# A change to a kernel

A Trainium2 kernel in raw Bass. Each change is traced through the code before it is run; then its result is given, and at the end why.

## The inputs

From the reference program:

~~~python
D_MODEL = 2048
BATCH = 1
SEQ = 256
DEPTH = 2
CHUNK = 64
N_MIXERS = 2
N_ATTN_LAYERS = (DEPTH + 1) // 2
N_GLA_LAYERS = DEPTH // 2
DIFF_HEAD_DIM = 128
DIFF_HEADS = D_MODEL // (2 * DIFF_HEAD_DIM)
Q_BLOCK = 128
GLA_HEADS = 4
GLA_KEY_DIM = D_MODEL // 2
GLA_VAL_DIM = D_MODEL
GLA_DK = GLA_KEY_DIM // GLA_HEADS
GLA_DV = GLA_VAL_DIM // GLA_HEADS
GLA_GATE_RANK = 16
GLA_GATE_TAU = 16.0
D_FF = 4 * D_MODEL
DN_ALPHA = (2.0 * DEPTH) ** 0.25
DN_BETA = (8.0 * DEPTH) ** -0.25
LN_EPS = 1e-5
RMS_EPS = 1e-6
kernel_name = "hybrid_diffattn_gla_deepnorm_encoder"
_drawn_inputs = setup_inputs
def setup_inputs(seed: int = 0) -> dict:
    key = jax.random.key(seed)
    ks = jax.random.split(key, 20)
    D = D_MODEL
    NA, NG = N_ATTN_LAYERS, N_GLA_LAYERS
    def nrm(k, shape, scale):
        return jax.random.normal(k, shape, jnp.float32) * scale
    x = nrm(ks[0], (BATCH, SEQ, D), 1.0)
    qk_cols = 4 * DIFF_HEADS * DIFF_HEAD_DIM
    v_cols = 2 * DIFF_HEADS * DIFF_HEAD_DIM
    attn_w_qkv = jnp.concatenate(
        [nrm(ks[1], (NA, D, qk_cols), D ** -0.5),
         nrm(ks[2], (NA, D, v_cols), D ** -0.5 * DN_BETA)], axis=-1)
    attn_w_o = nrm(ks[3], (NA, v_cols, D), v_cols ** -0.5 * DN_BETA)
    attn_lambda = nrm(ks[4], (NA, 4, DIFF_HEAD_DIM), 0.1)
    attn_subln = 1.0 + nrm(ks[5], (NA, 2 * DIFF_HEAD_DIM), 0.01)
    gla_w_in = jnp.concatenate(
        [nrm(ks[6], (NG, D, 2 * GLA_KEY_DIM), D ** -0.5),
         nrm(ks[7], (NG, D, GLA_VAL_DIM), D ** -0.5 * DN_BETA),
         nrm(ks[8], (NG, D, GLA_VAL_DIM), D ** -0.5),
         nrm(ks[9], (NG, D, GLA_GATE_RANK), D ** -0.5)], axis=-1)
    gla_w_gk2 = nrm(ks[10], (NG, GLA_GATE_RANK, GLA_KEY_DIM), GLA_GATE_RANK ** -0.5)
    gla_b_gk = nrm(ks[11], (NG, GLA_KEY_DIM), 0.01)
    gla_norm = 1.0 + nrm(ks[12], (NG, GLA_DV), 0.01)
    gla_w_o = nrm(ks[13], (NG, GLA_VAL_DIM, D), GLA_VAL_DIM ** -0.5 * DN_BETA)
    mlp_w1 = nrm(ks[14], (DEPTH, D, D_FF), D ** -0.5 * DN_BETA)
    mlp_w2 = nrm(ks[15], (DEPTH, D_FF, D), D_FF ** -0.5 * DN_BETA)
    ln_g = 1.0 + nrm(ks[16], (DEPTH, 2, D), 0.01)
    ln_b = nrm(ks[17], (DEPTH, 2, D), 0.01)
    return {"x": x,
            "attn_w_qkv": attn_w_qkv, "attn_w_o": attn_w_o,
            "attn_lambda": attn_lambda, "attn_subln": attn_subln,
            "gla_w_in": gla_w_in, "gla_w_gk2": gla_w_gk2, "gla_b_gk": gla_b_gk,
            "gla_norm": gla_norm, "gla_w_o": gla_w_o,
            "mlp_w1": mlp_w1, "mlp_w2": mlp_w2,
            "ln_g": ln_g, "ln_b": ln_b}
def setup_inputs(seed=0):
    import zlib
    import numpy as np
    out = dict(_drawn_inputs(seed))
    spreads = {}
    factors = {'attn_subln': 8.0, 'gla_b_gk': 8.0, 'gla_norm': 8.0, 'ln_g': 2.692, 'ln_b': 2.732}
    for name, (base, spread) in spreads.items():
        noise = np.random.default_rng([zlib.crc32(name.encode()), seed]).standard_normal(out[name].shape)
        drawn = base * np.exp(spread * noise) if base else spread * noise
        out[name] = __import__('jax').numpy.asarray(drawn.astype(out[name].dtype))
    for name, factor in factors.items():
        out[name] = (out[name] * factor).astype(out[name].dtype)
    return out
~~~

## The kernel

This version passes the check below. Parts that the changes do not touch are left out, as marked.

~~~python
import math
from contextlib import ExitStack
import concourse.bass as bass
from concourse import mybir
F32 = mybir.dt.float32
F32R = mybir.dt.float32r
ALU = mybir.AluOpType
ACT = mybir.ActivationFunctionType
P = 128
D = 2048
SEQ = 256
TB = SEQ // P
KT = D // P
COLS = 512
TILES = 4
KPT = KT // TILES
QUARTERS = D // COLS
DEPTH = 2
FF = 4 * D
CHUNKS = FF // D
# ... lines 21 to 28 left out
KEY = D // 2
DK = KEY // GLA_HEADS
DKT = DK // P
DV = D // GLA_HEADS
# ... lines 33 to 39 left out
G_MLP = [G_WO + QUARTERS, 0]
G_GLA = G_MLP[0] + 8 * CHUNKS
G_VR = G_GLA + 4
G_GWO = G_VR + 2 * GLA_HEADS
G_MLP[1] = G_GWO + QUARTERS
COLS_MLP = [2 * PAIRS, 2 * PAIRS + 4 * CHUNKS + 4]
COLS_GLA = 2 * PAIRS + 4 * CHUNKS
RES_MLP = [QUARTERS, 2 * QUARTERS + 4 * CHUNKS]
RES_GWO = QUARTERS + 4 * CHUNKS
ROWS_WO = PAIRS
ROWS_MLP = [ROWS_WO + QUARTERS, 0]
ROWS_VR = ROWS_MLP[0] + 4 * CHUNKS
# ... lines 52 to 57 stand in the diff
    with ctx:
        def sb(name, shape, dt=F32):
            return ctx.enter_context(nc.sbuf_tensor(name, shape, dt))
        def sem(name):
# ... lines 62 to 68 stand in the diff
        f_at = nc.sbuf_base
        F_hold = sb("F_hold", [P, f_bytes // 4])
        F = nc.alloc_sbuf_tensor_at("F", [P, KT, 2, SEQ], F32R, offset=f_at)
        G = nc.alloc_sbuf_tensor_at("G", [P, GLA_HEADS, DKT, 4, SEQ], F32, offset=f_at)
        G_QD, G_KI, G_D, G_R = range(4)
        wz_hi = sb("wz_hi", [P, KT, RANK], F32R)
        wz_lo = sb("wz_lo", [P, KT, RANK], F32R)
        work = sb("work", [P, 7168])
        ident = sb("ident", [P, P])
        b_gk = sb("b_gk", [P, KEY // P])
        ln_stats = sb("ln_stats", [P, TB, QUARTERS, 6])
        ln_mean_var = sb("ln_mean_var", [P, TB, 2])
        ln_rstd = sb("ln_rstd", [P, TB, 2])
        minus_half = sb("minus_half", [P, 2])
        row_max = sb("row_max", [P, 4])
        neg_max = sb("neg_max", [P, 4])
        row_sum = sb("row_sum", [P, 4])
        inv_sum = sb("inv_sum", [P, 4])
        neg_lam_inv = sb("neg_lam_inv", [P, 2])
        lam_parts = sb("lam_parts", [P, 4])
        neg_lam = sb("neg_lam", [P, 1])
        sq_sum = sb("sq_sum", [P, 2, 2])
        rms_rstd = sb("rms_rstd", [P, 2, 2, 2])
        chunk_decay = sb("chunk_decay", [P, GLA_HEADS * DKT, 2])
        def part(at, *dims):
            n = math.prod(dims)
# ... lines 95 to 100 left out
        ln_gb = part(0, 2, D)
# ... lines 102 to 105 left out
        v_rows = part(2048, TB, COLS)
# ... lines 107 to 132 left out
        ps = ctx.enter_context(nc.psum_tensor("ps", [P, 8, COLS], F32))
        x_loaded = [sem(f"x_loaded{q}") for q in range(QUARTERS)]
        raw_full = [sem(f"raw_full{j}") for j in range(TILES)]
        small_loaded = sem("small_loaded")
        gb_loaded = sem("gb_loaded")
        gk2_loaded = sem("gk2_loaded")
        gain_loaded = sem("gain_loaded")
        out_stored = sem("out_stored")
        consts_ready = sem("consts_ready")
# ... lines 142 to 147 stand in the diff
        res_added = sem("res_added")
        ln_dve = sem("ln_dve")
        ln_var = sem("ln_var")
        ln_pow = sem("ln_pow")
        ln_quarter = sem("ln_quarter")
        ln_turned = sem("ln_turned")
        x_hi = sem("x_hi")
        x_lo = sem("x_lo")
        res_scaled = sem("res_scaled")
# ... lines 157 to 213 left out
        w_1 = [mlp_w1[m].rearrange("(t p) n -> p t n", p=P) for m in range(DEPTH)]
# ... lines 215 to 219 left out
        def place(L, i):
            return (i % TB, i // TB) if L == 0 else (i // QUARTERS, i % QUARTERS)
        block = ctx.enter_context(nc.Block())
        @block.sync
        def _(sp):
            def load_group(g, w, col, row=0):
                for j in range(TILES):
                    sp.wait_ge(lo_ready, 4 * g + j - 3)
                    sp.dma_start(raw[:, j], w[:, bass.ds(row + KPT * j, KPT), bass.ds(col, COLS)]
                                 ).then_inc(raw_full[j], 16)
            for q in range(QUARTERS):
                c = slice(q * COLS, (q + 1) * COLS)
                for t in range(TB):
                    sp.dma_start(res[:, t, c], x_rows[:, t, c]).then_inc(x_loaded[q], 16)
                sp.dma_start(raw[:, q], w_qkv[:, KPT * q:KPT * (q + 1), 0:COLS]).then_inc(raw_full[q], 16)
            load_group(1, w_qkv, D)
            with sp.Fori(0, PAIRS - 1) as c:
                load_group(3 * c + 2, w_qkv, 2 * D + COLS * c)
                load_group(3 * c + 3, w_qkv, COLS * c + COLS)
                load_group(3 * c + 4, w_qkv, COLS * c + (D + COLS))
            load_group(3 * PAIRS - 1, w_qkv, 2 * D + COLS * (PAIRS - 1))
            with sp.Fori(0, QUARTERS) as q:
                load_group(q + G_WO, w_o, COLS * q)
            def load_mlp(m):
                with sp.Fori(0, CHUNKS) as ch:
                    with sp.Fori(0, QUARTERS) as q:
                        load_group(8 * ch + q + G_MLP[m], w_1[m], D * ch + COLS * q)
                    with sp.Fori(0, QUARTERS) as q:
                        load_group(8 * ch + q + (G_MLP[m] + 4), w_2[m], COLS * q, KT * ch)
            load_mlp(0)
            with sp.Fori(0, 4) as q:
                load_group(q + G_GLA, w_in, COLS * q)
            with sp.Fori(0, GLA_HEADS) as h:
                load_group(2 * h + G_VR, w_in, COLS * h + 2 * KEY)
                load_group(2 * h + (G_VR + 1), w_in, COLS * h + (2 * KEY + D))
            with sp.Fori(0, QUARTERS) as q:
                load_group(q + G_GWO, w_go, COLS * q)
            load_mlp(1)
            for i in range(TB * QUARTERS):
                t, q = place(4, i)
                c = slice(q * COLS, (q + 1) * COLS)
                sp.wait_ge(ln_quarter, 8 * 3 + i + 1)
                sp.dma_start(out_rows[:, t, c], res[:, t, c]).then_inc(out_stored, 16)
            sp.wait_ge(out_stored, 16 * TB * QUARTERS)
        @block.gpsimd
        def _(pool):
            def load_gb(layer, i):
                for n, src in enumerate((ln_g, ln_b)):
                    pool.dma_start(ln_gb[:, n, :], src[layer, i].partition_broadcast(P)).then_inc(gb_loaded, 16)
            def scale_residual(L):
                for i in range(TB * QUARTERS):
                    t, q = place(L, i)
# ... lines 272 to 277 stand in the diff
                    pool.tensor_tensor(ln_rstd[:, t, 1:2], ln_rstd[:, t, 0:1], minus_half[:, 0:1],
                                       ALU.pow).then_inc(ln_pow, 1)
            def rms_power(n, hp):
                pool.wait_ge(ms_ready, n + 1)
                pool.tensor_tensor(rms_rstd[:, hp, 1, :], rms_rstd[:, hp, 0, :], minus_half[:, :],
                                   ALU.pow).then_inc(rms_pow, 1)
            def gla_power(h):
                pool.wait_ge(gms_ready, h + 1)
# ... lines 286 to 300 left out
            pool.dma_start(wz_raw, w_in[:, :, 2 * KEY + 2 * D:]).then_inc(small_loaded, 16)
            scale_residual(0)
            with pool.Fori(0, PAIRS) as c:
                rms_power(2 * c, 0)
                rms_power(2 * c + 1, 1)
            pool.wait_ge(o_turned, HEADS)
            load_gb(0, 0)
            ln_powers(1)
# ... lines 309 to 314 stand in the diff
            pool.dma_start(w_gk2[0:RANK, :], gla_w_gk2[0]).then_inc(gk2_loaded, 16)
            sm = scan_mask.rearrange("p (c t) -> p c t", t=CHUNK)
            pool.memset(scan_mask, 1.0).then_inc(consts_ready, 1)
            pool.wait_ge(consts_ready, 7)
            pool.memset(sm[:, :, 0:1], 0.0).then_inc(consts_ready, 1)
            def stage_keys(h):
                if not isinstance(h, int) or h:
                    pool.wait_ge(pairs_done, h)
                pool.tensor_copy(part(0, 2048), G[:, bass.ds(h, 1)].rearrange("p h a b c -> p (h a b c)")
                                 ).then_inc(keys_staged, 1)
            def mask_pairs(h):
                pool.wait_ge(pairs_copied, h + 1)
                pool.sem_inc(pairs_seen, 1)
# ... lines 328 to 338 left out
            with pool.Fori(0, GLA_HEADS - 1) as h:
                mask_pairs(h)
                stage_keys(h + 1)
                gla_power(h)
                gain_r(h)
            mask_pairs(GLA_HEADS - 1)
            gla_power(GLA_HEADS - 1)
            gain_r(GLA_HEADS - 1)
            pool.wait_ge(go_turned, 2 * GLA_HEADS)
            load_gb(1, 0)
            ln_powers(3)
# ... lines 350 to 355 stand in the diff
            def mm(o, w, m, start, stop):
                return pe.matmul(o, w, m, start=start, stop=stop)
            def rows_pass(g, t, acts, after=None):
                acc = ps[:, 4 * t, :]
                for j in range(TILES):
                    if t == 0:
                        pe.wait_ge(lo_ready, 4 * g + j + 1)
                    for k in range(KPT):
                        a = 4 * j + k
                        first, last = a == 0, a == KT - 1
                        mm(acc, acts[:, a, 0, blk(t)], hi[:, j, k, :], first, False)
                        mm(acc, acts[:, a, 0, blk(t)], lo[:, j, k, :], False, False)
                        m = mm(acc, acts[:, a, 1, blk(t)], hi[:, j, k, :], False, last)
                    if t == 1:
                        m.then_inc(w_used, 1)
                    elif j == TILES - 1:
                        m.then_inc(first_block_done, 1)
                    if after and (t, j) in after:
                        after[t, j]()
            def rows_late(g, acts, ready, bank_free, after=None):
                for t, tiles in ((0, (0, 1, 2)), (1, (0, 1, 2)), (0, (3,)), (1, (3,))):
                    for j in tiles:
                        if j == 0:
                            pe.wait_ge(*bank_free[t])
                        if t == 0:
                            pe.wait_ge(lo_ready, 4 * g + j + 1)
                            pe.wait_ge(*ready(j))
                        acc = ps[:, 4 * t, :]
                        for k in range(KPT):
                            a = 4 * j + k
                            mm(acc, acts[:, a, 0, blk(t)], hi[:, j, k, :], a == 0, False)
                            mm(acc, acts[:, a, 0, blk(t)], lo[:, j, k, :], False, False)
                            m = mm(acc, acts[:, a, 1, blk(t)], hi[:, j, k, :], False, a == KT - 1)
                        if t == 1:
                            m.then_inc(w_used, 1)
                        elif j == TILES - 1:
# ... lines 392 to 400 stand in the diff
                        for i in range(4):
                            acc = ps[:, 4 * par + i, :]
                            if first:
                                mm(acc, hi[:, j, k, blk(i)], acts[:, a, :, :], True, False)
                            m = mm(acc[:, 0:SEQ], lo[:, j, k, blk(i)], acts[:, a, 0, :], False, False)
                            if not first:
                                m = mm(acc, hi[:, j, k, blk(i)], acts[:, a, :, :], False, last)
                        if k == KPT - 1:
                            m.then_inc(w_used, 1)
                        if after and (j, k) in after:
                            after[j, k]()
            def turn_quarter(L, i):
# ... lines 413 to 419 left out
                for b in range(QUARTERS):
                    m = pe.transpose(ps[:, LN_BANKS[i % 3], blk(b)], res[:, t, blk(4 * q + b)], ident[:, :])
                m.then_inc(ln_turned, 1)
            def cols_by_block(g, L, after=None):
                turn = {(0, 1, 3): 4, (0, 3, 0): 5, (1, 0, 1): 6, (1, 1, 1): 7}
                for t in range(TB):
                    for j in range(TILES):
                        if t == 0:
                            pe.wait_ge(hi_ready, 4 * g + j + 1)
                        else:
                            pe.wait_ge(lo_ready, 4 * g + j + 1)
                        pe.wait_ge(x_lo, 8 * L + QUARTERS * t + j + 1)
                        for k in range(KPT):
                            a = 4 * j + k
                            for i in range(4):
                                acc = ps[:, i, :].rearrange("p (s t) -> p s t", s=2)
                                m = mm(acc[:, :, blk(t)], hi[:, j, k, blk(i)], X[:, a, :, blk(t)], t == 0 and a == 0, False)
                                if t:
                                    m = mm(acc[:, 0, :], lo[:, j, k, blk(i)], X[:, a, 0, :], False, a == KT - 1)
                            if t == 1 and k == KPT - 1:
# ... lines 440 to 442 left out
                            if after and (t, j, k) in after:
                                after[t, j, k]()
            def first_group():
                turn = {(0, 0): 2, (0, 1): 3, (1, 0): 4, (1, 1): 5, (2, 0): 6, (2, 1): 7}
                for j in range(TILES):
                    pe.wait_ge(hi_ready, j + 1)
                    pe.wait_ge(x_lo, 2 * j + 2)
                    for k in range(KPT):
                        a = 4 * j + k
                        for i in range(4):
                            mm(ps[:, i, :], hi[:, j, k, blk(i)], X[:, a, :, :], a == 0, False)
                        if (j, k) in turn:
                            turn_quarter(0, turn[j, k])
                    pe.wait_ge(lo_ready, j + 1)
                    for k in range(KPT):
                        a = 4 * j + k
                        for i in range(4):
                            m = mm(ps[:, i, 0:SEQ], lo[:, j, k, blk(i)], X[:, a, 0, :], False, a == KT - 1)
# ... lines 461 to 495 left out
            def v_group(g, c):
                pe.wait_ge(halves_added, 4 * c + 2)
                rows_pass(g, 0, X, {(0, 1): lambda: scores(2 * c, 0, c)})
                pe.wait_ge(halves_added, 4 * c + 4)
                rows_pass(g, 1, X, {(1, 0): lambda: scores(2 * c + 1, 1, c), (1, 1): lambda: turn_mixed(2 * c, 0)})
            first_group()
            pe.wait_ge(x_lo, 8)
            cols_group(1, 1, X)
            with pe.Fori(0, PAIRS - 1) as c:
# ... lines 505 to 508 left out
                cols_group(3 * c + 3, 0, X, {
# ... lines 510 to 514 left out
                cols_group(3 * c + 4, 1, X)
# ... lines 516 to 521 left out
            def out_groups(g0, r0, n, acts):
                with pe.Fori(0, n) as q:
                    pe.wait_ge(res_added, 2 * q + (2 * r0 - 1))
                    rows_pass(q + g0, 0, acts)
                    pe.wait_ge(res_added, 2 * q + 2 * r0)
                    rows_pass(q + g0, 1, acts)
            def last_out_group(g, r, acts, L):
                pe.wait_ge(res_added, 2 * r - 1)
                rows_pass(g, 0, acts)
                pe.wait_ge(res_added, 2 * r)
                if L == 4:
                    rows_pass(g, 1, acts)
                    return
                rows_pass(g, 1, acts, {(1, 1): lambda: (turn_quarter(L, 0), turn_quarter(L, 1)),
# ... lines 536 to 564 stand in the diff
                        rows_pass(8 * ch + q + (g0 + 5), 0, F)
# ... lines 566 to 573 stand in the diff
            mlp(0, 1)
            def gate_inputs():
                pe.wait_ge(x_lo, 24)
                pe.wait_ge(res_added, 2 * RES_GWO)
                z = ps[0:RANK, 4, :]
                for a in range(KT):
                    if a == 0:
                        mm(z, wz_hi[:, a, :], X[:, a, :, :], True, False)
                    m = mm(z[:, 0:SEQ], wz_lo[:, a, :], X[:, a, 0, :], False, False)
                    if a:
                        m = mm(z, wz_hi[:, a, :], X[:, a, :, :], False, a == KT - 1)
# ... lines 585 to 595 left out
            cols_group(G_GLA + 1, 1, X)
            pe.wait_ge(halves_added, 2 * COLS_GLA + 2)
            cols_group(G_GLA + 2, 0, X)
            pe.wait_ge(halves_added, 2 * COLS_GLA + 4)
            cols_group(G_GLA + 3, 1, X)
# ... lines 601 to 620 left out
            def r_group(h):
                pe.wait_ge(v_copied, 2 * h + (2 * PAIRS + 1))
                rows_pass(2 * h + (G_VR + 1), 0, X, {(0, 0): lambda: key_pairs(h), (0, 3): lambda: weigh_gla(h)})
                pe.wait_ge(v_copied, 2 * h + (2 * PAIRS + 2))
                rows_pass(2 * h + (G_VR + 1), 1, X)
            pe.wait_ge(halves_added, 2 * COLS_GLA + 6)
            rows_pass(G_VR, 0, X)
            pe.wait_ge(halves_added, 2 * COLS_GLA + 8)
            rows_pass(G_VR, 1, X)
            with pe.Fori(0, GLA_HEADS - 1) as h:
                r_group(h)
                pe.wait_ge(r_gated, 2 * h + 1)
                rows_pass(2 * h + (G_VR + 2), 0, X, {(0, 3): lambda: turn_gla(h, 0)})
                pe.wait_ge(r_gated, 2 * h + 2)
                rows_pass(2 * h + (G_VR + 2), 1, X, {(1, 0): lambda: turn_gla(h, 1)})
# ... lines 636 to 639 left out
            out_groups(G_GWO + 1, RES_GWO + 1, QUARTERS - 2, F)
# ... lines 641 to 643 left out
        def _(act):
            def split_hi(g, j):
                act.wait_ge(raw_full[j], 16 * g + 16)
                if not isinstance(g, int) or g:
                    act.wait_ge(w_used, 4 * g + j - 3)
                act.activation(hi[:, j], raw[:, j], ACT.Copy).then_inc(hi_ready, 1)
            def split_some(g, n):
                for j in range(n):
                    split_hi(g, j)
            def split_all(g):
                split_some(g, TILES)
            def copy_halves(g, n, par, dst, slots=2, scale=1.0):
                act.wait_ge(w_used, 4 * g + 4)
                for s in range(2):
# ... lines 658 to 662 left out
                    b = 4 * par + 2 * s
                    d = dst if slots == 1 else dst[:, s]
                    act.activation(d, ps[:, b:b + 2, SEQ:], ACT.Copy, scale=scale).then_inc(half_copied, 1)
            def x_hi_quarter(L, i):
                t, q = place(L, i)
                act.wait_ge(ln_turned, 8 * L + i + 1)
                act.activation(X[:, 4 * q:4 * q + 4, 0, blk(t)],
                               ps[:, LN_BANKS[i % 3], :].rearrange("p (b t) -> p b t", t=P),
                               ACT.Copy).then_inc(x_hi, 1)
            for i in range(TB * QUARTERS):
                x_hi_quarter(0, i)
                if i % 2:
                    split_hi(0, i // 2)
            def exps(n, hp):
                act.wait_ge(neg_max_ready, n + 1)
                for s in range(2):
                    for t, (a, b) in enumerate(((0, P), (P, 384))):
# ... lines 680 to 682 left out
            def copy_mixedT(n, hp):
                act.wait_ge(mixed_turned, n + 1)
                act.activation(mixedT[:, hp, :], ps[:, 3 + 4 * hp, 0:384], ACT.Copy).then_inc(mixedT_ready, 1)
# ... lines 686 to 690 left out
            def o_hi_head(n, hp):
                act.wait_ge(o_turned, n + 1)
                act.activation(F[:, bass.ds(2 * n, 2), 0, :],
                               ps[:, 7 - 2 * hp, :].rearrange("p (e t) -> p e t", e=2), ACT.Copy).then_inc(o_hi, 1)
            def copy_v(k, bank_done, dst):
                act.wait_ge(*bank_done)
                act.activation(dst, ps[:, 4 * k, :], ACT.Copy).then_inc(v_copied, 1)
            def v_window(g, c):
                exps(2 * c, 0)
                copy_v(0, (first_block_done, c + 1), v_rows[:, 0, :])
                split_hi(g + 1, 0)
                exps(2 * c + 1, 1)
                copy_mixedT(2 * c, 0)
                split_hi(g + 1, 1)
                copy_v(1, (w_used, 4 * g + 4), v_rows[:, 1, :])
                split_hi(g + 1, 2)
                split_hi(g + 1, 3)
            split_some(1, 3)
            copy_halves(0, 0, 0, qk_half, 1, Q_SCALE)
            act.wait_ge(small_loaded, 64)
            act.activation(wz_hi[:, :, :], wz_raw, ACT.Copy).then_inc(wz_hi_ready, 1)
            act.wait_ge(lam_dots, 2)
            act.activation(lam_parts[:, 2:4], lam_parts[:, 0:2], ACT.Exp).then_inc(lam_exps, 1)
            split_hi(1, 3)
            split_some(2, 3)
            copy_halves(1, 1, 1, qk_half, 1)
            split_hi(2, 3)
            with act.Fori(0, PAIRS - 1) as c:
                v_window(3 * c + 2, c)
                g = 3 * c + 3
                split_hi(g + 1, 0)
                copy_mixedT(2 * c + 1, 1)
                squares(2 * c, 0)
                split_hi(g + 1, 1)
                squares(2 * c + 1, 1)
                split_hi(g + 1, 2)
# ... lines 727 to 729 left out
                split_hi(g + 1, 3)
                split_some(g + 2, 3)
                copy_halves(g + 1, 2 * c + 3, 1, qk_half, 1)
                split_hi(g + 2, 3)
# ... lines 734 to 739 left out
            split_hi(G_WO + 1, 0)
            o_hi_head(2 * c + 1, 1)
            for j in range(1, TILES):
                split_hi(G_WO + 1, j)
            with act.Fori(0, 2) as q:
                split_all(q + (G_WO + 2))
            def ln_window(g, L):
                if L == 4:
                    return
                split_hi(g + 1, 0)
                split_hi(g + 1, 1)
                x_hi_quarter(L, 0)
                x_hi_quarter(L, 1)
                split_hi(g + 1, 2)
                x_hi_quarter(L, 2)
                x_hi_quarter(L, 3)
                split_hi(g + 1, 3)
# ... lines 757 to 783 stand in the diff
            mlp(0, 1)
            split_hi(G_GLA + 1, 0)
            split_hi(G_GLA + 1, 1)
            act.wait_ge(z_done, 1)
            act.activation(z_half[0:RANK, :], ps[0:RANK, 4, SEQ:], ACT.Copy).then_inc(z_half_copied, 1)
            split_hi(G_GLA + 1, 2)
            act.wait_ge(gk_done, 1)
            for i in range(KEY // P):
                a = act.activation(gate[:, i, :], ps[:, 4 + i // 2, (i % 2) * SEQ:(i % 2 + 1) * SEQ],
# ... lines 793 to 797 left out
            act.activation(gk_tmp, gk_tmp, ACT.Exp, scale=-1.0).then_inc(gk_act, 1)
            act.wait_ge(gk_act, 3)
            act.activation(gk_tmp, gk_tmp, ACT.Ln, bias=1.0).then_inc(gk_act, 1)
            split_hi(G_GLA + 1, 3)
            act.wait_ge(scanned, 8)
            Gf = G[:, :, :, :, :].rearrange("p h e k t -> p (h e) k t")
            act.activation(Gf[:, :, G_QD, :], cum, ACT.Exp, scale=1.0 / TAU).then_inc(decays_ready, 1)
            copy_halves(G_GLA, COLS_GLA, 0, gla_half)
            split_some(G_GLA + 2, 3)
            act.activation(Gf[:, :, G_KI, :], cum, ACT.Exp, scale=-1.0 / TAU).then_inc(decays_ready, 1)
            act.wait_ge(to_last_ready, 1)
            act.activation(Gf[:, :, G_D, :].rearrange("p i (b c t) -> p i b c t", b=2, c=2)[:, :, :, 0, :],
                           to_last[:, :, 0::2, :], ACT.Exp, scale=1.0 / TAU).then_inc(decays_ready, 1)
            act.activation(Gf[:, :, G_R, CHUNK:P], to_last[:, :, 1, :], ACT.Exp, scale=1.0 / TAU
                           ).then_inc(decays_ready, 1)
            act.activation(chunk_decay[:, :, :],
                           cum.rearrange("p i (c t) -> p i c t", t=CHUNK)[:, :, 1:3, CHUNK - 1],
                           ACT.Exp, scale=1.0 / TAU).then_inc(decays_ready, 1)
            for u in range(1, 4):
                if u > 1:
                    split_some(G_GLA + 1 + u, 3)
                copy_halves(G_GLA + u, COLS_GLA + u, u % 2, gla_half)
                split_hi(G_GLA + 1 + u, 3)
            def o_hi_gla(h, t):
                act.wait_ge(go_turned, 2 * h + t + 1)
                act.activation(F[:, bass.ds(4 * h, 4), 0, blk(t)],
                               ps[:, 5 + t, :].rearrange("p (e t) -> p e t", t=P), ACT.Copy).then_inc(go_hi, 1)
            def exp_r_block(h, t):
# ... lines 826 to 829 left out
                act.activation(sig, ps[:, 4 * t, :], ACT.Exp, scale=-1.0).then_inc(exp_r, 1)
            def r_window(h, last=False):
                act.wait_ge(pairs_done, h + 1)
                act.activation(pairT, ps[:, 1, 0:384], ACT.Copy).then_inc(pairs_copied, 1)
                exp_r_block(h, 0)
                split_hi(2 * h + (G_VR + 2), 0)
# ... lines 836 to 839 left out
                split_hi(2 * h + (G_VR + 2), 1)
                split_hi(2 * h + (G_VR + 2), 2)
                if last:
                    exp_r_block(h, 1)
                split_hi(2 * h + (G_VR + 2), 3)
# ... lines 845 to 850 left out
            with act.Fori(0, GLA_HEADS - 1) as h:
# ... lines 852 to 862 left out
            with act.Fori(0, 2) as q:
# ... lines 864 to 867 left out
        def _(dve):
            def split_lo(g, j):
                dve.wait_ge(hi_ready, 4 * g + j + 1)
                dve.tensor_tensor(lo[:, j], raw[:, j], hi[:, j].bitcast(F32), ALU.subtract).then_inc(lo_ready, 1)
            def split_some(g, n):
                for j in range(n):
                    split_lo(g, j)
            def split_all(g):
                split_some(g, TILES)
            def x_lo_quarter(L, i):
                t, q = place(L, i)
                dve.wait_ge(x_hi, 8 * L + i + 1)
                dve.tensor_tensor(X[:, 4 * q:4 * q + 4, 1, blk(t)],
                                  ps[:, LN_BANKS[i % 3], :].rearrange("p (b t) -> p b t", t=P),
                                  X[:, 4 * q:4 * q + 4, 0, blk(t)].bitcast(F32), ALU.subtract).then_inc(x_lo, 1)
            def add_residual(t, col, done):
                dve.wait_ge(*done)
                d = res[:, t, bass.ds(col, COLS)]
                dve.tensor_tensor(d, d, ps[:, 4 * t, :], ALU.add).then_inc(res_added, 1)
            for i in range(TB * QUARTERS):
                x_lo_quarter(0, i)
                if i % 2:
                    split_lo(0, i // 2)
            def softmax_max(n, hp):
# ... lines 892 to 894 left out
                dve.sem_inc(scores_seen, 1)
                for s in range(2):
                    for t, (a, b) in enumerate(((0, P), (P, 384))):
                        i = 2 * s + t
                        dve.tensor_tensor_reduce(probs[:, s, a:b], ps[:, 1 + s, a:b], mask[:, a:b], 1.0, MASKED,
                                                 ALU.add, ALU.max, row_max[:, i:i + 1]).then_inc(maxes, 1)
                dve.wait_ge(maxes, 4 * n + 4)
                dve.tensor_scalar(neg_max[:, :], row_max[:, :], -1.0, None, ALU.mult).then_inc(neg_max_ready, 1)
            def mix_maps(n, hp):
# ... lines 904 to 908 left out
                for t, (a, b) in enumerate(((0, P), (P, 384))):
# ... lines 910 to 914 left out
                for t, (a, b) in enumerate(((0, P), (P, 384))):
                    m = dve.scalar_tensor_tensor(out=mixed[:, a:b], in0=probs[:, 0, a:b], scalar=inv_sum[:, t:t + 1],
                                                 in1=probs[:, 1, a:b], op0=ALU.mult, op1=ALU.add)
                m.then_inc(mixed_ready, 1)
            def normalise(n, hp):
                dve.wait_ge(sq_done, 2 * n + 2)
                dve.tensor_scalar(rms_rstd[:, hp, 0, :], sq_sum[:, hp, :], 1.0 / SEQ, RMS_EPS,
                                  ALU.mult, ALU.add).then_inc(ms_ready, 1)
# ... lines 923 to 927 left out
            def o_lo_head(n, hp):
                dve.wait_ge(o_hi, n + 1)
                dve.tensor_tensor(F[:, bass.ds(2 * n, 2), 1, :],
                                  ps[:, 7 - 2 * hp, :].rearrange("p (e t) -> p e t", e=2),
                                  F[:, bass.ds(2 * n, 2), 0, :].bitcast(F32), ALU.subtract).then_inc(o_lo, 1)
            def add_halves(n, par, dst, scale=None):
                for s in range(2):
                    dve.wait_ge(half_copied, 2 * n + (s + 1))
                    b = 4 * par + 2 * s
                    left = ps[:, b:b + 2, 0:SEQ]
                    if scale is None:
                        dve.tensor_tensor(dst[:, 2 * s:2 * s + 2, :], left, qk_half, ALU.add).then_inc(halves_added, 1)
                    else:
                        dve.scalar_tensor_tensor(out=dst[:, 2 * s:2 * s + 2, :], in0=left, scalar=scale, in1=qk_half,
                                                 op0=ALU.mult, op1=ALU.add).then_inc(halves_added, 1)
            def v_window(g, c):
                softmax_max(2 * c, 0)
                mix_maps(2 * c, 0)
                split_lo(g + 1, 0)
                softmax_max(2 * c + 1, 1)
                mix_maps(2 * c + 1, 1)
                split_lo(g + 1, 1)
                split_lo(g + 1, 2)
                split_lo(g + 1, 3)
            split_some(1, 3)
# ... lines 953 to 955 left out
            for i in range(2):
                dve.tensor_tensor_reduce(lam_rows[:, 2 * i, :], lam_rows[:, 2 * i, :], lam_rows[:, 2 * i + 1, :],
                                         1.0, 0.0, ALU.mult, ALU.add, lam_parts[:, i:i + 1]).then_inc(lam_dots, 1)
# ... lines 959 to 964 left out
            split_lo(1, 3)
            split_some(2, 3)
            add_halves(1, 1, kT)
            split_lo(2, 3)
            with dve.Fori(0, PAIRS - 1) as c:
                v_window(3 * c + 2, c)
                g = 3 * c + 3
                split_lo(g + 1, 0)
                normalise(2 * c, 0)
                split_lo(g + 1, 1)
                normalise(2 * c + 1, 1)
                split_lo(g + 1, 2)
# ... lines 977 to 979 left out
                split_lo(g + 1, 3)
                split_some(g + 2, 3)
                add_halves(2 * c + 3, 1, kT)
                split_lo(g + 2, 3)
# ... lines 984 to 988 left out
            split_lo(G_WO + 1, 0)
            o_lo_head(2 * c + 1, 1)
            split_lo(G_WO + 1, 1)
            def stats_of(t, q, r, static):
                dve.wait_ge(res_added, 2 * r + (t + 1))
                if static:
                    dve.bn_stats(ln_stats[:, t, q, :], res[:, t, q * COLS:(q + 1) * COLS]).then_inc(ln_dve, 1)
                else:
                    dve.bn_stats(ln_stats[:, t, bass.ds(q, 1), :].rearrange("p a b -> p (a b)"),
                                 res[:, t, bass.ds(COLS * q, COLS)]).then_inc(ln_dve, 1)
            def out_window(g, q, r, rows, with_stats, static=False, late=False, split=0):
                if late:
                    for j in range(split, TILES - 1):
                        split_lo(g + 1, j)
                add_residual(0, COLS * q, (first_block_done, rows + 1))
                if with_stats:
                    stats_of(0, q, r, static)
                if late:
                    split_lo(g + 1, 3)
                else:
                    split_all(g + 1)
                add_residual(1, COLS * q, (w_used, 4 * g + 4))
                if with_stats:
                    stats_of(1, q, r, static)
            LN_STEPS = 2 * QUARTERS + TB * (1 + QUARTERS)
            def ln_start(L, t):
# ... lines 1015 to 1018 left out
                dve.tensor_scalar(ln_rstd[:, t, 0:1], ln_mean_var[:, t, 1:2], LN_EPS, None,
                                  ALU.add).then_inc(ln_var, 1)
                dve.wait_ge(gb_loaded, 32 * L)
            def centre(L, t, q):
                c = slice(q * COLS, (q + 1) * COLS)
                dve.scalar_tensor_tensor(out=res[:, t, c], in0=res[:, t, c], scalar=ln_mean_var[:, t, 0:1],
                                         in1=ln_gb[:, 0, c], op0=ALU.subtract, op1=ALU.mult).then_inc(ln_dve, 1)
            def scale(L, t, q):
                c = slice(q * COLS, (q + 1) * COLS)
# ... lines 1028 to 1030 left out
                dve.scalar_tensor_tensor(out=res[:, t, c], in0=res[:, t, c], scalar=ln_rstd[:, t, 1:2],
                                         in1=ln_gb[:, 1, c], op0=ALU.mult, op1=ALU.add).then_inc(ln_quarter, 1)
            def ln_at(L, t):
                return LN_STEPS * (L - 1) + (2 * QUARTERS - 1 + t) + t * (1 + QUARTERS)
            def ln_window(g, r, rows, L):
                q = QUARTERS - 1
                add_residual(0, COLS * q, (first_block_done, rows + 1))
                stats_of(0, q, r, True)
                ln_start(L, 0)
                for f, i in ((centre, 0), (centre, 1), (scale, 0), (centre, 2), (scale, 1), (centre, 3), (scale, 2),
                             (scale, 3)):
                    f(L, 0, i)
                if L < 4:
                    x_lo_quarter(L, 0)
                    x_lo_quarter(L, 1)
                    split_lo(g + 1, 0)
                    x_lo_quarter(L, 2)
                add_residual(1, COLS * q, (w_used, 4 * g + 4))
                stats_of(1, q, r, True)
                ln_start(L, 1)
                for i in range(QUARTERS):
                    centre(L, 1, i)
                    scale(L, 1, i)
                    if L < 4:
                        x_lo_quarter(L, 3 + i)
                        if i > 1:
                            split_lo(g + 1, i - 1)
                if L < 4:
                    x_lo_quarter(L, 7)
                    split_lo(g + 1, 3)
            dve.wait_ge(res_scaled, 8)
            out_window(G_WO, 0, 0, ROWS_WO, True, True, True, 2)
# ... lines 1063 to 1070 stand in the diff
                    b = 4 * par + 2 * s
                    dve.tensor_tensor(mlp_hidden[:, s], ps[:, b:b + 2, 0:SEQ], mlp_half[:, s], ALU.add
                                      ).then_inc(halves_added, 1)
                for s in range(2):
# ... lines 1075 to 1081 stand in the diff
                                      F[:, bass.ds(fk + 2 * s, 2), 0, :].bitcast(F32), ALU.subtract
                                      ).then_inc(f_lo, 1)
# ... lines 1084 to 1102 stand in the diff
                ln_window(g0 + 8 * ch + 7, r0 + 4 * ch + 3, w0 + 4 * ch + 3, L + 1)
            mlp(0, 1)
            split_lo(G_GLA + 1, 0)
            split_lo(G_GLA + 1, 1)
            dve.wait_ge(z_half_copied, 1)
            dve.tensor_tensor(zT[0:RANK, :], ps[0:RANK, 4, 0:SEQ], z_half[0:RANK, :], ALU.add).then_inc(zT_ready, 1)
            split_lo(G_GLA + 1, 2)
            dve.wait_ge(gk_act, 4)
            dve.scalar_tensor_tensor(out=gate, in0=gate, scalar=0.0, in1=gk_tmp, op0=ALU.min, op1=ALU.subtract
# ... lines 1112 to 1114 left out
            for i in range(GLA_HEADS * DKT):
                dve.tensor_tensor_scan(cum[:, i, :], scan_mask, gate[:, i, :], 0.0, ALU.mult, ALU.add
                                       ).then_inc(scanned, 1)
            split_lo(G_GLA + 1, 3)
# ... lines 1119 to 1122 left out
            def gla_q(u):
# ... lines 1124 to 1126 left out
                for s in range(2):
                    dve.wait_ge(half_copied, 2 * n + s + 1)
                    b = 4 * (u % 2) + 2 * s
                    dve.tensor_tensor(gla_qk[:, s], ps[:, b:b + 2, 0:SEQ], gla_half[:, s], ALU.add
# ... lines 1131 to 1137 left out
            def gla_k_sums(u):
# ... lines 1139 to 1142 left out
                for s in range(2):
                    dve.wait_ge(half_copied, 2 * n + s + 1)
                    b = 4 * (u % 2) + 2 * s
                    dve.tensor_tensor(gla_qk[:, s], ps[:, b:b + 2, 0:SEQ], gla_half[:, s], ALU.add
# ... lines 1147 to 1175 left out
            split_some(G_GLA + 2, 3)
            gla_q(1)
            split_lo(G_GLA + 2, 3)
            split_some(G_GLA + 3, 3)
            gla_k_sums(0)
            split_lo(G_GLA + 3, 3)
            gla_k(0)
            split_some(G_GLA + 4, 3)
            gla_k_sums(1)
            split_lo(G_GLA + 4, 3)
            gla_k(1)
            split_all(G_VR + 1)
            def gate_r_block(h, t):
                dve.wait_ge(exp_r, 2 * h + (t + 1))
                dve.tensor_scalar(sig, sig, 1.0, None, ALU.add).then_inc(sig_step, 1)
# ... lines 1191 to 1198 left out
            def r_window(h, last=False):
                gate_r_block(h, 0)
                split_lo(2 * h + (G_VR + 2), 0)
                dve.wait_ge(gsq_done, 2 * h + 2)
                dve.tensor_scalar(rms_rstd[:, 0, 0, :], sq_sum[:, 0, :], 1.0 / DV, RMS_EPS,
                                  ALU.mult, ALU.add).then_inc(gms_ready, 1)
                split_lo(2 * h + (G_VR + 2), 1)
                split_lo(2 * h + (G_VR + 2), 2)
                if not last:
                    split_lo(2 * h + (G_VR + 2), 3)
# ... lines 1209 to 1211 left out
                if last:
                    split_lo(2 * h + (G_VR + 2), 3)
                norm_gla(h, 1)
            def o_lo_gla(h, t):
                dve.wait_ge(go_hi, 2 * h + (t + 1))
                dve.tensor_tensor(F[:, bass.ds(4 * h, 4), 1, blk(t)],
                                  ps[:, 5 + t, :].rearrange("p (e t) -> p e t", t=P),
                                  F[:, bass.ds(4 * h, 4), 0, blk(t)].bitcast(F32), ALU.subtract).then_inc(go_lo, 1)
            with dve.Fori(0, GLA_HEADS - 1) as h:
# ... lines 1221 to 1230 left out
            with dve.Fori(1, QUARTERS - 1) as q:
# ... lines 1232 to 1236 left out
_OUTS = [((1, SEQ, D), "float32")]
def kernel(**inputs):
# ... lines 1239 to 1248 left out
    for i, (shape, dtype) in enumerate(_OUTS):
# ... lines 1250 to 1255 left out
~~~

## The check

Each version is built for the chip and then run in the instruction-level simulator with its race detector on. The run must end, and the outputs must be finite and agree with the reference within bounds. A version can fail by a data race, a semaphore race, a deadlock, NaN or inf, wrong values, a read of memory that it has not written, or a refusal by the build. The simulator fills memory that was never written with NaN and refuses most reads of bytes that still belong to an earlier tile. The race detector takes semaphore waits and drains, with what follows from them, as order. Queue order serves between TensorE's matmuls and transposes, except in the row-tile case below; on another engine it does not order a compute instruction's write after an earlier compute instruction's read, whatever the distance. It also counts as data races, when nothing orders them, two engines on one PSUM bank and 32-partition quadrant, reads included; two matmuls from different row tiles of one tiling mode into one bank and quadrant; and two Pool instructions in which different Q7 cores both read or both write the same 16 partitions, the cores being counted from each operand's start partition. A wait on an engine's compute instruction covers its earlier compute instructions. Most reads of SBUF or PSUM bytes last written under another tensor's name are refused, padding included.

## Change 1, to the kernel above

~~~diff
--- before.py
+++ after.py
@@ -52,6 +52,7 @@
 ROWS_GWO = ROWS_VR + 2 * GLA_HEADS
 ROWS_MLP[1] = ROWS_GWO + QUARTERS
 LN_BANKS = (5, 6, 7)
+ADDED = (1, 3)
 def build(nc, x, attn_w_qkv, attn_w_o, attn_lambda, attn_subln, gla_w_in, gla_w_gk2, gla_b_gk,
           gla_norm, gla_w_o, mlp_w1, mlp_w2, ln_g, ln_b, out):
     ctx = ExitStack()
@@ -62,7 +63,9 @@
             return ctx.enter_context(nc.semaphore(name))
         raw = sb("raw", [P, TILES, KPT, COLS])
         hi = sb("hi", [P, TILES, KPT, COLS], F32R)
-        lo = sb("lo", [P, TILES, KPT, COLS], F32R)
+        lo_at = nc.sbuf_base
+        lo_sum = sb("lo_sum", [P, TILES, KPT, COLS])
+        lo = nc.alloc_sbuf_tensor_at("lo", [P, TILES, KPT, COLS], F32R, offset=lo_at)
         X = sb("X", [P, KT, 2, SEQ], F32R)
         res = sb("res", [P, TB, D])
         f_bytes = KT * 2 * SEQ * 4
@@ -142,6 +145,8 @@
         hi_ready = sem("hi_ready")
         lo_ready = sem("lo_ready")
         w_used = sem("w_used")
+        neg_ready = sem("neg_ready")
+        lo_added = {j: sem(f"lo_added{j}") for j in ADDED}
         first_block_done = sem("first_block_done")
         half_copied = sem("half_copied")
         halves_added = sem("halves_added")
@@ -272,6 +277,13 @@
                     pool.wait_ge(ln_turned, 8 * L + i + 1)
                     r = res[:, t, q * COLS:(q + 1) * COLS]
                     pool.tensor_scalar(r, r, ALPHA, None, ALU.mult).then_inc(res_scaled, 1)
+            def add_tiles(m):
+                with pool.Fori(0, CHUNKS) as ch:
+                    for u in range(1, QUARTERS):
+                        for i, j in enumerate(ADDED):
+                            pool.wait_ge(neg_ready, 6 * ch + (24 * m + 2 * (u - 1) + i + 1))
+                            pool.dma_start(lo_sum[:, j], w_1[m][:, KPT * j:KPT * (j + 1), bass.ds(D * ch + COLS * u, COLS)],
+                                           accum_op=ALU.add).then_inc(lo_added[j], 16)
             def ln_powers(L):
                 for t in range(TB):
                     pool.wait_ge(ln_var, 2 * (L - 1) + t + 1)
@@ -309,6 +321,7 @@
             scale_residual(1)
             pool.wait_ge(ln_quarter, 8)
             load_gb(0, 1)
+            add_tiles(0)
             ln_powers(2)
             scale_residual(2)
             pool.wait_ge(ln_quarter, 16)
@@ -350,6 +363,7 @@
             scale_residual(3)
             pool.wait_ge(ln_quarter, 24)
             load_gb(1, 1)
+            add_tiles(1)
             ln_powers(4)
         @block.tensor
         def _(pe):
@@ -392,9 +406,11 @@
                             m.then_inc(first_block_done, 1)
                         if after and (t, j) in after:
                             after[t, j]()
-            def cols_group(g, par, acts, after=None):
+            def cols_group(g, par, acts, after=None, added=None):
                 for j in range(TILES):
                     pe.wait_ge(lo_ready, 4 * g + j + 1)
+                    if added is not None and j in ADDED:
+                        pe.wait_ge(lo_added[j], added)
                     for k in range(KPT):
                         a = 4 * j + k
                         first, last = a == 0, a == KT - 1
@@ -536,29 +552,29 @@
                                        (1, 2): lambda: turn_quarter(L, 2), (1, 3): lambda: turn_quarter(L, 3)})
             out_groups(G_WO + 1, 1, QUARTERS - 2, F)
             last_out_group(G_WO + 3, 3, F, 1)
-            def up_pair(m, L, g, n, r, first):
+            def up_pair(m, L, g, n, r, p, ch, first=False):
                 pe.wait_ge(res_added, 2 * r - 1)
                 pe.wait_ge(halves_added, 2 * n - 2)
                 if first:
                     cols_by_block(g, L)
                     pe.wait_ge(x_lo, 8 * L + 8)
                 else:
-                    cols_group(g, 0, X)
+                    cols_group(g, 0, X, added=48 * ch + (16 * (3 * CHUNKS * m) + 32) if p else None)
                 pe.wait_ge(res_added, 2 * r)
                 pe.wait_ge(halves_added, 2 * n)
-                cols_group(g + 1, 1, X)
+                cols_group(g + 1, 1, X, added=48 * ch + (16 * (3 * CHUNKS * m) + (48 if p else 16)))
             def down_first(m, ch, g, n, r):
                 rows_late(g, F, lambda j: (f_lo, 8 * ch + (32 * m + 2 * j + 2)),
                           ((halves_added, 2 * n - 2), (halves_added, 2 * n)))
             def mlp(m, L):
                 g0, n0, r0 = G_MLP[m], COLS_MLP[m], RES_MLP[m]
-                up_pair(m, L, g0, n0, r0, True)
-                up_pair(m, L, g0 + 2, n0 + 2, r0, False)
+                up_pair(m, L, g0, n0, r0, 0, 0, True)
+                up_pair(m, L, g0 + 2, n0 + 2, r0, 1, 0)
                 down_first(m, 0, g0 + 4, n0 + 4, r0)
                 out_groups(g0 + 5, r0 + 1, 3, F)
                 with pe.Fori(1, CHUNKS - 1) as ch:
-                    with pe.Fori(0, 2) as p:
-                        up_pair(m, L, 8 * ch + 2 * p + g0, 4 * ch + 2 * p + n0, 4 * ch + r0, False)
+                    for p in range(2):
+                        up_pair(m, L, 8 * ch + (2 * p + g0), 4 * ch + (2 * p + n0), 4 * ch + r0, p, ch)
                     down_first(m, ch, 8 * ch + (g0 + 4), 4 * ch + (n0 + 4), 4 * ch + r0)
                     with pe.Fori(0, 3) as q:
                         pe.wait_ge(res_added, 8 * ch + 2 * q + (2 * r0 + 1))
@@ -566,8 +582,8 @@
                         pe.wait_ge(res_added, 8 * ch + 2 * q + (2 * r0 + 2))
                         rows_pass(8 * ch + q + (g0 + 5), 1, F)
                 ch = CHUNKS - 1
-                with pe.Fori(0, 2) as p:
-                    up_pair(m, L, 2 * p + (g0 + 8 * ch), 2 * p + (n0 + 4 * ch), r0 + 4 * ch, False)
+                for p in range(2):
+                    up_pair(m, L, 2 * p + (g0 + 8 * ch), 2 * p + (n0 + 4 * ch), r0 + 4 * ch, p, ch)
                 down_first(m, ch, g0 + 8 * ch + 4, n0 + 4 * ch + 4, r0 + 4 * ch)
                 out_groups(g0 + 8 * ch + 5, r0 + 4 * ch + 1, 2, F)
                 last_out_group(g0 + 8 * ch + 7, r0 + 4 * ch + 3, F, L + 1)
@@ -757,27 +773,34 @@
                 for i in range(QUARTERS, TB * QUARTERS):
                     x_hi_quarter(L, i)
             ln_window(G_WO + 3, 1)
-            def up_window(g, n, par, k, fk):
-                split_some(g + 1, 3)
+            def negate_hi(j):
+                act.activation(lo[:, j], raw[:, j], ACT.Copy, scale=-1.0).then_inc(neg_ready, 1)
+            def up_window(g, n, par, k, fk, added):
+                for j in range(3):
+                    split_hi(g + 1, j)
+                    if added and j in ADDED:
+                        negate_hi(j)
                 copy_halves(g, n, par, mlp_half)
                 split_hi(g + 1, 3)
+                if added:
+                    negate_hi(3)
                 for s in range(2):
                     act.wait_ge(squared, k + (s + 1))
                     act.activation(F[:, bass.ds(fk + 2 * s, 2), 0, :], mlp_hidden[:, s], ACT.Copy).then_inc(f_hi, 1)
             def mlp(m, L):
                 g0, n0 = G_MLP[m], COLS_MLP[m]
                 with act.Fori(0, CHUNKS - 1) as ch:
-                    with act.Fori(0, 2) as p:
+                    for p in range(2):
                         for e in range(2):
-                            up_window(8 * ch + 2 * p + (g0 + e), 4 * ch + 2 * p + (n0 + e), e,
-                                      8 * ch + 4 * p + (32 * m + 2 * e), 8 * p + 4 * e)
+                            up_window(8 * ch + (2 * p + g0 + e), 4 * ch + (2 * p + n0 + e), e,
+                                      8 * ch + (4 * p + 32 * m + 2 * e), 8 * p + 4 * e, 2 * p + e < 3)
                     with act.Fori(0, 4) as q:
                         split_all(8 * ch + q + (g0 + 5))
                 ch = CHUNKS - 1
-                with act.Fori(0, 2) as p:
+                for p in range(2):
                     for e in range(2):
                         up_window(2 * p + (g0 + e + 8 * ch), 2 * p + (n0 + e + 4 * ch), e,
-                                  4 * p + (32 * m + 2 * e + 8 * ch), 8 * p + 4 * e)
+                                  4 * p + (32 * m + 2 * e + 8 * ch), 8 * p + 4 * e, 2 * p + e < 3)
                 with act.Fori(0, 3) as q:
                     split_all(q + (g0 + 8 * ch + 5))
                 ln_window(g0 + 8 * ch + 7, L + 1)
@@ -1063,8 +1086,15 @@
             with dve.Fori(1, QUARTERS - 1) as q:
                 out_window(q + G_WO, q, q, q + ROWS_WO, True)
             ln_window(G_WO + 3, 3, ROWS_WO + 3, 1)
-            def up_window(g, n, par, k, fk):
-                split_some(g + 1, 3)
+            def pass_added(n):
+                dve.wait_ge(neg_ready, n)
+                dve.sem_inc(lo_ready, 1)
+            def up_window(g, n, par, k, fk, added=None):
+                for j in range(3):
+                    if added is not None and j in ADDED:
+                        pass_added(added + 1)
+                    else:
+                        split_lo(g + 1, j)
                 dve.wait_ge(lo_ready, 4 * g + 7)
                 for s in range(2):
                     dve.wait_ge(half_copied, 2 * n + (s + 1))
@@ -1075,7 +1105,10 @@
                     dve.wait_ge(halves_added, 2 * n + (s + 1))
                     dve.scalar_tensor_tensor(out=mlp_hidden[:, s], in0=mlp_hidden[:, s], scalar=0.0,
                                              in1=mlp_hidden[:, s], op0=ALU.max, op1=ALU.mult).then_inc(squared, 1)
-                split_lo(g + 1, 3)
+                if added is not None:
+                    pass_added(added + 2)
+                else:
+                    split_lo(g + 1, 3)
                 for s in range(2):
                     dve.wait_ge(f_hi, k + (s + 1))
                     dve.tensor_tensor(F[:, bass.ds(fk + 2 * s, 2), 1, :], mlp_hidden[:, s],
@@ -1084,19 +1117,23 @@
             def mlp(m, L):
                 g0, n0, r0, w0 = G_MLP[m], COLS_MLP[m], RES_MLP[m], ROWS_MLP[m]
                 with dve.Fori(0, CHUNKS - 1) as ch:
-                    with dve.Fori(0, 2) as p:
+                    for p in range(2):
                         for e in range(2):
-                            up_window(8 * ch + 2 * p + (g0 + e), 4 * ch + 2 * p + (n0 + e), e,
-                                      8 * ch + 4 * p + (32 * m + 2 * e), 8 * p + 4 * e)
+                            u = 2 * p + e
+                            up_window(8 * ch + (2 * p + g0 + e), 4 * ch + (2 * p + n0 + e), e,
+                                      8 * ch + (4 * p + 32 * m + 2 * e), 8 * p + 4 * e,
+                                      6 * ch + (24 * m + 2 * u) if u < 3 else None)
                     dve.wait_ge(res_scaled, 8 * (L + 1))
                     out_window(8 * ch + (g0 + 4), 0, 4 * ch + r0, 4 * ch + w0, False, True, True)
                     with dve.Fori(1, QUARTERS) as q:
                         out_window(8 * ch + q + (g0 + 4), q, 4 * ch + q + r0, 4 * ch + q + w0, False)
                 ch = CHUNKS - 1
-                with dve.Fori(0, 2) as p:
+                for p in range(2):
                     for e in range(2):
+                        u = 2 * p + e
                         up_window(2 * p + (g0 + e + 8 * ch), 2 * p + (n0 + e + 4 * ch), e,
-                                  4 * p + (32 * m + 2 * e + 8 * ch), 8 * p + 4 * e)
+                                  4 * p + (32 * m + 2 * e + 8 * ch), 8 * p + 4 * e,
+                                  6 * ch + 24 * m + 2 * u if u < 3 else None)
                 out_window(g0 + 8 * ch + 4, 0, r0 + 4 * ch, w0 + 4 * ch, True, True, True)
                 with dve.Fori(1, QUARTERS - 1) as q:
                     out_window(q + (g0 + 8 * ch + 4), q, q + (r0 + 4 * ch), q + (w0 + 4 * ch), True)
~~~

### Trace

1. The hunks, in the order of the diff.
- `ADDED = (1, 3)`: tile indices inside a weight group.
- `lo_sum` (F32) takes the bytes of `lo`. `lo` becomes an F32R tensor placed at `lo_at`, the same bytes.
- New semaphores are `neg_ready`, `lo_added[1]` and `lo_added[3]`.
- Pool: `add_tiles(m)` issues accumulating DMAs from `w_1[m]` into `lo_sum[:, j]`.
- Pool: `add_tiles(0)` goes after `load_gb(0, 1)`, and `add_tiles(1)` after `load_gb(1, 1)`.
- PE: `cols_group` gains `added`, which waits on `lo_added[j]`. `up_pair` passes the counts, and the `p` loops unroll in Python.
- ACT: `negate_hi(j)` writes `lo[:, j]` from `raw` at scale -1.0.
- DVE: `pass_added` replaces `split_lo` for tiles 1 and 3 of groups u = 1..3.

2. Space and address. `lo` was 4*4*512*4 = 32768 bytes per partition, and `lo_sum` has the same size. `alloc_sbuf_tensor_at` adds none, in the way that `F_hold` backs `F` and `G`. Total space is unchanged.

3. Do the `neg_ready` counts agree? ACT negates when `2 * p + e < 3`, tile 1 and then tile 3, so 6 per chunk and 24 per MLP.
- Pool waits for `6 * ch + (24 * m + 2 * (u - 1) + i + 1)`. For m=0, ch=0 that is 1,2 / 3,4 / 5,6. For ch=2, u=2 it is 15, 16. For m=1, ch=3, u=3 it is 47, 48.
- DVE passes `6 * ch + 24 * m + 2 * u` as `added` and waits for +1 and +2. The first is 1, 2 and the last is 18+24+4+{1,2} = 47, 48.
The three engines agree.

4. Do the `lo_added[j]` counts agree? Each semaphore gets 3 DMAs per chunk, which is 48, and 192 per MLP. PE waits for +16 at p=0's second group, and for +32 and +48 at p=1. For m=1, ch=3 the last wait is 144+192+48 = 384 = 16*24. Group u=0 passes None, because it is split the old way: the window before it is not an up window. `48 * ch + ... if p else None` parses as the whole sum under the condition. A second DMA on one of these semaphores cannot be in flight beside the first. Its negate stands after `act.wait_ge(w_used, 4 * g + j - 3)`, and that matmul waited for the first DMA.

5. Does the raw reload remain guarded? SP waits for `lo_ready >= 4 * g + j - 3` before it refills `raw[:, j]`. `pass_added` waits for the negate, which follows `split_hi` on ACT, so both reads of `raw[:, 1]` are over. The DMA takes its source from HBM. For an added tile the slot is free.

6. Is the overwrite of `lo[:, j]` by ACT ordered after its PE readers? `split_hi(g + 1, j)` with its `w_used` wait stands just before `negate_hi(j)` on the same queue. The wait holds for the negate as well.

7. Could Pool block the rest? `add_tiles(0)` needs negates from MLP 0, and everything those need (`ln_powers(1)`, `scale_residual(1)`, the gains) has been issued before it. `ln_powers(2)` is needed only at the end of that MLP. `add_tiles(1)` stands after `ln_powers(3)` and `scale_residual(3)`. No cycle appears.

8. Is the DMA legal? An accumulating DMA must be issued from GpSimd, and it is. `lo_sum` and the weights are both float32, so nothing is cast. The Trainium skill's DMA page warns that an accumulate reads its destination and writes it later, so nothing else may touch those bytes in between. The negate has completed by `neg_ready`, and PE waits for the full 16 per DMA. The hazard is closed in time.

9. Arithmetic. Writing `-raw` into F32R gives -hi if rounding is symmetric in sign. Adding w then gives w - hi, the value that the DVE subtract produced. The values would be right.

10. Under which name are the bytes written and read? First added tile, m=0, ch=0, u=1, j=1:
- ACT writes `lo[:, 1]` with `act.activation(lo[:, j], raw[:, j], ACT.Copy, scale=-1.0)`, under the name `lo`.
- Pool's `pool.dma_start(lo_sum[:, j], ..., accum_op=ALU.add)` reads its destination to add to it, under the name `lo_sum`. Those bytes were last written as `lo`.
- PE then reads `lo[:, j, k, blk(i)]`, the bytes that the DMA adds to through `lo_sum`.
The check refuses most reads of bytes last written under another tensor's name. Does any write under the reader's own name come in between? For the DMA no: only the negate writes between `w_used` and the DMA. The semaphores order these accesses but leave the ownership of the bytes alone. `F` and `G` share bytes too, but the printed lines write each of them before reading it under its own name. Here the handover of data across names is the purpose of the code.

11. `pass_added` itself: `dve.sem_inc(lo_ready, 1)` follows `split_lo(g + 1, 0)` and `wait_ge(neg_ready, ...)`. Nothing makes DVE's sequencer hold it until that subtract completes. The Trainium skill's PSUM page says a sequencer-only increment waits only for dispatch. PE's wait for `4 * g + 1` could then be met by the increment meant for tile 1 while tile 0 is still being written, and SP's refill of `raw[:, 0]` likewise.
How near is it? The subtract covers 2048 fp32 elements, about 2.3 us. ACT needs `split_hi(1)` plus the negate, each 2048 at 1.2 GHz, about 3.8 us after `hi_ready` for tile 0. Usually the subtract ends first, but no line forces it. The pass for tile 3 is safer, because `dve.wait_ge(lo_ready, 4 * g + 7)` stands before it. This is a second fault, possible under a detector that does not take queue order as completion for a bare increment.

12. Weighing. The counts, the buffer guards and the queue order of the change hold. Two faults remain. The cross-name read in step 10 occurs on every schedule, at the first accumulating DMA of MLP 0. The bare increment in step 11 depends on how the increment is modelled and, on timing, mostly resolves well. The forecast is a refused read of bytes that belong to another tensor, with a semaphore race as the alternative.

Verdict before the run: it reads memory that it has not written, or goes out of bounds (chance of passing: 14 in 100).

### Result

The version failed with a semaphore race.

~~~text
SemaphoreRace: DVE (I-11016) increments semaphore 115:lo_ready from 69 to 70 and is not ordered after SP (I-12504)'s wait for it >= 67, which can be met by DVE (I-10991) (incremented it to 67) and also by this update: on hardware the wait may pass after either.
~~~

## Trying a fix

Step 11 found it: I-11016 (69 to 70) is `pass_added`'s bare increment for tile 1, unordered after the subtract I-10991 (to 67) that SP's I-12504 counts. The repair tried here first waits for the preceding subtracts, `4 * g + 5`. Tile 3 already has `4 * g + 7`.

~~~diff
--- before.py
+++ after.py
@@ -1093,4 +1093,5 @@
                 for j in range(3):
                     if added is not None and j in ADDED:
+                        dve.wait_ge(lo_ready, 4 * g + (j + 4))
                         pass_added(added + 1)
                     else:
~~~

With j = 1 the wait asks for 4 * g + 5, the count after tile 0's subtract in group g + 1. All earlier increments are then complete, so no wait for a lower count can be met by the bare one instead. Only DVE's own issued work feeds the wait, so no deadlock arises. The main risk is a second fault hidden so far: step 10's reads across `lo` and `lo_sum`. Chance of passing: 42 in 100.

The patched version read memory that it had not written, or went out of bounds.

~~~text
RuntimeError: Attempt to read data for sbuf tensor lo_sum (id: 8) accessed memory that's potentially conflicting with
  - lo_49 (line 68, 
~~~

### A second try, on top of the first

The first fault is gone: no race on `lo_ready` is reported, and a second fault that it hid now shows, the one in step 10. The message, cut after "line 68", refuses a read of `lo_sum` because the bytes conflict with `lo_49`. `negate_hi(j)` writes `lo[:, j]`; after `neg_ready`, `add_tiles` accumulates into `lo_sum[:, j]`, and the accumulate reads those same bytes under the other name. The lines that place `lo` at `lo_at` over `lo_sum` set it off. The repair must use one name for the negate, the accumulate and the matmul. An F32R `lo` as the DMA's own destination keeps every writer of the matmul operand at F32R, which a float32 view would not.

~~~diff
--- before.py
+++ after.py
@@ -64,7 +64,5 @@
         raw = sb("raw", [P, TILES, KPT, COLS])
         hi = sb("hi", [P, TILES, KPT, COLS], F32R)
-        lo_at = nc.sbuf_base
-        lo_sum = sb("lo_sum", [P, TILES, KPT, COLS])
-        lo = nc.alloc_sbuf_tensor_at("lo", [P, TILES, KPT, COLS], F32R, offset=lo_at)
+        lo = sb("lo", [P, TILES, KPT, COLS], F32R)
         X = sb("X", [P, KT, 2, SEQ], F32R)
         res = sb("res", [P, TB, D])
@@ -283,5 +281,5 @@
                         for i, j in enumerate(ADDED):
                             pool.wait_ge(neg_ready, 6 * ch + (24 * m + 2 * (u - 1) + i + 1))
-                            pool.dma_start(lo_sum[:, j], w_1[m][:, KPT * j:KPT * (j + 1), bass.ds(D * ch + COLS * u, COLS)],
+                            pool.dma_start(lo[:, j], w_1[m][:, KPT * j:KPT * (j + 1), bass.ds(D * ch + COLS * u, COLS)],
                                            accum_op=ALU.add).then_inc(lo_added[j], 16)
             def ln_powers(L):
~~~

All accesses to these bytes now go by the name `lo`, so neither the accumulate nor PE reads across names, and the space stays 32768 bytes per partition. The DMA now casts float32 to F32R while accumulating; the Trainium skill's DMA page allows each of the two from GpSimd. Their combination is the main risk: the build may refuse it. The counts and waits are untouched, and the sum is rounded as the DVE subtract rounded it. Chance of passing: 50 in 100.

The patched version passed the check.

The last run bears out that the wait for `4 * g + 5` removes the `lo_ready` race; the first patched run stopped at the refused read, so its silence on `lo_ready` did not by itself show that the first fault was gone. The last run also confirms that the build and the simulator accept an accumulating DMA into the F32R `lo`; the rename without the wait was not run, and the patched version was not run on a chip. It cures both faults and keeps the offload. DVE now waits for tile 0's subtract before passing tile 1, and the DMA casts. The pass shows only that the outputs agree within bounds: the second try's statement that the sum is rounded as the DVE subtract rounded it remains unproven, since nothing printed tells where the accumulating DMA rounds.

## Why change 1 failed

A bare `sem_inc` with no covering wait or drain before it is no sign that earlier subtracts have completed; that rule is the check's, and step 11 cites it for the chip. Before the change, tile 1's increment rode on a DVE subtract, whose completion covers the earlier ones.

The second rule is the check's alone: most reads of SBUF or PSUM bytes must go by the name that last wrote them. One tensor `lo` meets it.

A chip could be harmed by the early increment too, though timing would usually hide it (not run).

The trace in hindsight. Step 11 found the race, but step 12 ranked it second and made it depend on "how the increment is modelled". The check takes waits and drains, with what follows from them, as order, so the race is present whatever the durations, and the timing estimate should not have lowered it.

Step 11 also named only tile 0 of the same group. The negate for group 17, tile 1 follows a `split_hi` that waits for the load of `raw[:, 1]`, which SP issues after its wait for `lo_ready` 66. That leaves group 16's tile 2 open, as the message reports, and with it SP's refill of `raw[:, 2]`. Step 5 checked only the slots of the added tiles, so step 12's statement that the buffer guards hold is false.

Step 10 was right on the accumulate as well: the first try's run refused its read of `lo_sum`. On this fault, step 12 erred only in putting it first. The first accumulating DMA and the bare increment are both released by `neg_ready` 1, so nothing put the DMA ahead.

The counts in steps 3 and 4 hold, and step 11 is right that the wait for `4 * g + 7` protects tile 3's pass. Step 8's "nothing is cast" described the alias; the patched version casts to F32R and passed.

To carry over. When a bare `sem_inc` is put on a counter that compute instructions also raise, trace the waits before it back to the last count they guarantee, and check every wait for a higher count that the early increment could meet. It races where it is ordered neither after that wait nor after the increments that the wait counts.
